# A change to a kernel

A Trainium2 kernel in raw Bass. Each change is traced through the code before it is run; then its result is given, and at the end why.

## The inputs

From the reference program:

~~~python
D_MODEL = 1024
BATCH = 1
SEQ = 512
DEPTH = 1
D_MIX = D_MODEL
HEAD_DIM = 64
ATTN_WIDTH = D_MIX // 2
CONV_WIDTH = D_MIX - ATTN_WIDTH
N_HEADS = ATTN_WIDTH // HEAD_DIM
N_KV_HEADS = 2
GQA_GROUP = N_HEADS // N_KV_HEADS
KV_WIDTH = N_KV_HEADS * HEAD_DIM
N_CONV_GROUPS = CONV_WIDTH // HEAD_DIM
WINDOW = 128
CONV_K = 3
IN_WIDTH = ATTN_WIDTH + 2 * KV_WIDTH + 3 * CONV_WIDTH
N_KEYS = 128
N_EXPERTS = N_KEYS * N_KEYS
PEER_HEADS = 8
PEER_TOPK = 16
D_KEY = 256
D_HALF = D_KEY // 2
PEER_CHUNK = 128
EPS = 1e-6
NEG = -1e30
DEPTH_2 = 2
N_MIXERS = 2
MLA_HEADS = 8
MLA_Q_LORA = 256
MLA_KV_LORA = 256
MLA_NOPE = 128
MLA_ROPE = 64
MLA_V = 128
ROPE_THETA = 10000.0
Q_BLOCK = 128
HGRN_HEADS = 8
HGRN_DK = D_MODEL // HGRN_HEADS
HGRN_DV = D_MODEL // HGRN_HEADS
HGRN_CHUNK = 64
D_FF = ((8 * D_MODEL // 3 + 255) // 256) * 256
D_PLE = 256
LN_EPS = 1e-5
RMS_EPS = 1e-6
DEEPNORM_ALPHA = (2 * DEPTH_2) ** 0.25
DEEPNORM_BETA = (8 * DEPTH_2) ** -0.25
_drawn_inputs = setup_inputs
def setup_inputs(seed=0):
    out = dict(first_inputs(seed))
    for name, value in second_inputs(seed + 1).items():
        if name != "x":
            out[name + "_2"] = value
    return out
def setup_inputs(seed=0):
    import zlib
    import numpy as np
    out = dict(_drawn_inputs(seed))
    spreads = {}
    factors = {'norm1_g': 3.454,
     'b_in': 3.007,
     'attn_sinks': 8.0,
     'attn_out_g': 5.021,
     'conv_out_g': 5.349,
     'b_out': 4.044,
     'norm2_g': 4.016,
     'final_g': 3.237,
     'mla_q_norm_2': 8.0,
     'mla_kv_norm_2': 8.0,
     'hgrn_lb_logits_2': 8.0,
     'hgrn_out_norm_2': 5.839}
    for name, (base, spread) in spreads.items():
        noise = np.random.default_rng([zlib.crc32(name.encode()), seed]).standard_normal(out[name].shape)
        drawn = base * np.exp(spread * noise) if base else spread * noise
        out[name] = __import__('jax').numpy.asarray(drawn.astype(out[name].dtype))
    for name, factor in factors.items():
        out[name] = (out[name] * factor).astype(out[name].dtype)
    return out
~~~

## The kernel

This version passes the check below. Parts that the changes do not touch are left out, as marked.

~~~python
import numpy as np
import concourse.bass as bass
from concourse import mybir
from contextlib import ExitStack
F32 = mybir.dt.float32
F32R = mybir.dt.float32r
U32 = mybir.dt.uint32
I32 = mybir.dt.int32
ALU = mybir.AluOpType
ACT = mybir.ActivationFunctionType
AX = mybir.AxisListType.X
PLANES = 74
# ... lines 13 to 15 left out
KC = D // P
TB = T // P
RING = 4
SPLIT = 2
BLOCKS = 8
HEADS = 8
# ... lines 22 to 37 left out
for _i in range(2):
    if _i:
        PARTS += [("hgrn", 32), ("hgrn_o", 8)]
    PARTS += [(f"ffn_in{_i}", 2 * FF), (f"ffn_down{_i}", 24), (f"ple_gate{_i}", 8), (f"ple_proj{_i}", 2)]
FIRST = {}
NTILES = 0
for _name, _n in PARTS:
    FIRST[_name] = NTILES
    NTILES += _n
PRODUCTS = [("w_in", 19), ("w_out", 8), ("w_query", 16), ("keys", 16), ("up", NKEY)]
PRODUCTS += [("dqkv", 6), ("uq", 16), ("uv", 8), ("uk", 8), ("w_o", 8), ("ffn_in0", 2 * FF), ("ffn_down0", 8),
             ("ple_gate0", 8), ("ple_proj0", 8), ("hgrn", 32), ("hgrn_o", 8), ("ffn_in1", 2 * FF),
             ("ffn_down1", 8), ("ple_gate1", 8), ("ple_proj1", 8)]
PROD = {}
_p = 0
for _name, _n in PRODUCTS:
    PROD[_name] = _p
# ... lines 55 to 59 left out
for _q in range(2):
    EASED[PROD["uv"] + 8 + _q] = 2 + PROD["uv"] + (PROD["uv"] + _q) % 2 + 1
# ... lines 62 to 67 left out
SPLITS = [("norm1", 8), ("mix", 8), ("norm2", 8), ("x_mla", 8), ("cq", 2), ("ckv", 2), ("o_mla", 8), ("mix0", 8),
          ("ff0", FF), ("ffn0", 8), ("p0", 2), ("x_hgrn", 8), ("o_hgrn", 8), ("mix1", 8), ("ff1", FF), ("ffn1", 8),
          ("p1", 2)]
SPL = {}
_n0 = 0
for _name, _n in SPLITS:
    SPL[_name] = _n0
    _n0 += _n
PARTS_AT = dict(mixed=(32, 36), norm1=(0, 8), mix=(0, 8), norm2=(0, 8), x_mla=(0, 8),
                cq=(32, 36), ckv=(34, 38),
                o_mla=(24, 32), mix0=(0, 8), ff0=(22, 44), ffn0=(22, 30), p0=(58, 60), x_hgrn=(0, 8),
                o_hgrn=(56, 64), mix1=(0, 8), ff1=(22, 44), ffn1=(22, 30), p1=(58, 60))
# ... lines 80 to 92 left out
def build(nc, stream, ada_w, x_in, params, positions, ple_in, out, gate_map, gelu_map):
    with ExitStack() as ctx:
        def sb(name, shape, dt=F32):
            return ctx.enter_context(nc.sbuf_tensor(name, shape, dt))
        def sem(name):
            return ctx.enter_context(nc.semaphore(name))
        ps = ctx.enter_context(nc.psum_tensor("ps", [P, 8, T], F32))
        ring = [sb(f"ring{i}", [P, BLOCKS, P]) for i in range(RING)]
        whi = [sb(f"whi{i}", [P, BLOCKS, P], F32R) for i in range(SPLIT)]
        wlo = [sb(f"wlo{i}", [P, BLOCKS, P], F32R) for i in range(SPLIT)]
        X = sb("X", [P, KC, T])
        def overlay(name, first, n, dt):
            with nc.sbuf_tensor(f"{name}_before", [P, first, T], dt) if first else ExitStack():
                with nc.sbuf_tensor(name, [P, n, T], dt) as t:
                    return t
        parts = {name: [overlay(f"{name}_{side}", first, n, F32R) for side, first in zip(("hi", "lo"), PARTS_AT[name])]
# ... lines 109 to 127 left out
        dec = sb("dec", [P, HEADS, NCH])
# ... lines 129 to 133 left out
        whi_ready = sem("whi_ready")
        split_begun = sem("split_begun")
        hi_ready = sem("hi_ready")
        lo_ready = sem("lo_ready")
        tiles_started = sem("tiles_started")
        product_ready = sem("product_ready")
        bank_free = sem("bank_free")
# ... lines 141 to 193 left out
        ff_ready = sem("ff_ready")
        p_loaded = sem("p_loaded")
        forget_in = sem("forget_in")
        log_ready = sem("log_ready")
        cum_ready = sem("cum_ready")
        decay_in = sem("decay_in")
        decay_ready = sem("decay_ready")
        khat_ready = sem("khat_ready")
        kt_ready = sem("kt_ready")
# ... lines 203 to 208 stand in the diff
        hrstd_ready = sem("hrstd_ready")
        gap_ready = sem("gap_ready")
        gap_exp = sem("gap_exp")
        level_ready = sem("level_ready")
        pair_ready = sem("pair_ready")
        masked_ready = sem("masked_ready")
        intra_ready = sem("intra_ready")
        intra_taken = sem("intra_taken")
        delta_ready = sem("delta_ready")
        state_ready = sem("state_ready")
        gated_ready = sem("gated_ready")
# ... lines 220 to 237 left out
        ADA_FIRST, ADA_RING, ADA_ROWS = 24, 0, (56, 58)
        ADA_BANKS = ((7, 1), (6, 5))
        def ada_group(g):
            first = ADA_FIRST + 8 * g if g < 4 else ADA_RING + 8 * ((g - 4) % 3)
            view = A[:, first:first + 8, :].rearrange("p (k a) t -> p k (a t)", a=2)
# ... lines 243 to 265 left out
        HQ, HLF, HK, HVF, HG, HKH, HKT, HV, HGT, HE, HM, HMASK = 16, 18, 20, 22, 24, 26, 27, 28, 30, 32, 44, 46
        HSTATE, HO, HSQ, HRS = 48, 52, 54, 55
        FORGET, VALUE, OUT_GATE, QUERY = range(4)
        SLOTS = 8
        def two(first, h):
            return plane(first + h % 2)
        def states(h, c):
            first = HSTATE + 2 * (h % 2) + c // 4
            return A[:, first, c % 4 * P:c % 4 * P + P]
        def hi(name, j):
            return parts[name][0][:, j, :]
        def lo(name, j):
            return parts[name][1][:, j, :]
        NORM = {}
        NORM.update(norm1=(68, 72), heads=(68, 16), norm2=(68, 72), final=(68, 72),
                    cq=(68, 72), ckv=(68, 73), mix0=(68, 72), ffn0=(68, 72), mix1=(68, 72),
                    ffn1=(68, 72))
        AFTER = {"mix0": "mla", "ffn0": "ffn0", "mix1": "hgrn", "ffn1": "ffn1"}
# ... lines 284 to 290 left out
        RES = {"w_out": 0, "peer": 8, "mla": 16, "ffn0": 24, "ple0": 32, "hgrn": 40, "ffn1": 48, "ple1": 56}
# ... lines 292 to 294 left out
        def _(pe):
            mm = nc.tensor.matmul
            def tile_in(tile, i=0):
                pe.wait_ge(split_ready, i + tile + 1)
                return whi[tile % SPLIT], wlo[tile % SPLIT]
            def three(out_, left, right, start, stop):
                (lh, ll), (rh, rl) = left, right
                first = mm(out_, lh, rh, start=start, stop=False)
                mm(out_, lh, rl, start=False, stop=False)
                return first, mm(out_, ll, rh, start=False, stop=stop)
            def by_token(tiles, operand, kb, p0):
                pe.wait_ge(bank_free, 2 + p0)
                for k in range(kb):
                    wh, wl = tile_in(FIRST[tiles] + k)
                    pe.wait_ge(lo_ready, SPL[operand] + k + 1)
                    for j in range(2 * TB):
                        r, f = slice(j // 2 * P, j // 2 * P + P), slice(j % 2 * 4, j % 2 * 4 + 4)
                        right = tuple(x[:, f, :].rearrange("p b n -> p (b n)") for x in (wh, wl))
                        begun, last = three(ps[:, j, :], (hi(operand, k)[:, r], lo(operand, k)[:, r]), right, k == 0,
                                            k == kb - 1)
                        if j == 0:
# ... lines 316 to 322 stand in the diff
                n = dict(PRODUCTS)[name] if count is None else count
                body = max(SPLIT, 2 * pad // 8)
                per = body * 8 // pad
                def some(t0, p0, i, np_, eased={}):
                    for q in range(np_):
                        p = p0 + q
                        pe.wait_ge(bank_free, i * per + eased.get(p, p + 1))
                        for b in range(kb):
                            s, w = divmod(q * pad + b, 8)
                            if w == 0:
                                tile_in(t0 + s, i * body)
                            wh, wl = (x[(t0 + s) % SPLIT][:, w, :] for x in (whi, wlo))
                            if p == p_first:
                                pe.wait_ge(lo_ready, SPL[operand] + b + 1)
                            begun, last = three(ps[:, p % 2, :], (wh, wl), (hi(operand, b), lo(operand, b)), b == 0,
                                                b == kb - 1)
                            if w == 0:
                                begun.then_inc(tiles_started, 1)
                        last.then_inc(product_ready, 1)
                loops = n // per
                if mean_of:
                    def mean(j, i=0):
# ... lines 345 to 351 stand in the diff
                    with pe.Fori(2, loops) as i:
                        some(t0, p0, i, per)
                        mean(-2, i)
                        mean(-1, i)
                    mean(KC - 2)
                    mean(KC - 1).then_inc(mean_ready, 1)
                elif loops > 1:
                    with pe.Fori(0, loops) as i:
                        some(t0, p0, i, per)
                    if n > loops * per:
                        some(t0 + loops * body, p0 + loops * per, 0, n - loops * per)
                else:
                    some(t0, p0, 0, n, EASED)
# ... lines 365 to 383 left out
            def ada_sum(g):
                part = g // 2
                tiles, loaded, value = ada_group(g)
                pe.wait_ge(loaded, value)
                for k in range(4):
                    c = 4 * (g % 2) + k
                    for a, bank in enumerate(ADA_BANKS[part == 1]):
                        last = mm(ps[0:1, bank, :], cs[:, c:c + 1], tiles[:, k, a * T:(a + 1) * T], start=c == 0,
# ... lines 392 to 413 left out
            linear("w_in", "norm1", count=18)
            linear("w_in", "norm1", tiles="w_v", first=18, count=1)
            pe.wait_ge(consts_ready, 1)
            def win_scores(u):
# ... lines 418 to 420 left out
                lo = P if n == 0 else 0
                for g in range(4):
                    h = kv * 4 + WIN_ORDER[g]
                    r = slice(64 * (h % 2), 64 * (h % 2) + 64)
                    last = mm(ps[:, 2 + g // 2, (g % 2) * 256 + lo:(g % 2) * 256 + 256],
                              A[r, PQ + h // 2, n * P:(n + 1) * P], A[r, PKD + kv, (n - 1) * P + lo:(n + 1) * P],
                              start=True, stop=True)
                last.then_inc(scores_ready, 1)
            pe.wait_ge(bank_free, 2 + PROD["w_in"] + 6)
            win_scores(0)
            for u in range(UNITS):
# ... lines 432 to 434 left out
                if u == 0:
                    pe.wait_ge(bank_free, 2 + PROD["w_in"] + 19)
# ... lines 437 to 440 left out
                elif u % 2 == 0:
# ... lines 442 to 448 left out
                for g in range(4):
                    for kb in kbs:
                        i = g * 2 + kb
                        last = nc.tensor.transpose(ps[:, 4 + i // 4, (i % 4) * P:(i % 4) * P + P],
                                                   pv[:, g, kb * P:(kb + 1) * P], ident[:])
# ... lines 454 to 460 left out
                for g in range(4):
                    h = WIN_ORDER[g]
                    for kb in kbs:
                        t0 = (n - 1 + kb) * P
                        last = mm(ps[64 * (h % 2):64 * (h % 2) + 64, 6, (h // 2) * P:(h // 2) * P + P],
                                  A[:, PV, t0 + kv * 64:t0 + kv * 64 + 64], ptv[:, g * 2 + kb, :],
                                  start=kb == kbs[0], stop=kb == 1)
# ... lines 468 to 472 left out
            linear("w_out", "mix")
            sums("norm2")
            linear("w_query", "norm2")
            for t in range(2):
                tile_in(FIRST["keys"] + t)
                raw = ring[(FIRST["keys"] + t) % RING]
                for tb in range(TB):
                    for f in range(2):
                        p = PROD["keys"] + t * 8 + tb * 2 + f
                        pe.wait_ge(bank_free, p + 1)
                        if t == 0 and tb == 0:
                            pe.wait_ge(bank_free, 2 + PROD["w_query"] + 16)
                        for j in range(4):
# ... lines 486 to 488 left out
                            if tb == 0 and f == 0 and j == 0:
                                last.then_inc(tiles_started, 1)
                        last.then_inc(product_ready, 1)
            ps_gates = ps[:, 6:8, :].rearrange("p b (t i) -> p b t i", t=4)
            def up_step(t, i, s, k):
                p = PROD["up"] + t + s
                if k == 0:
                    tile_in(FIRST["up"] + t + s, i * 2)
                    pe.wait_ge(bank_free, i * 2 + p + 1)
                wh, wl = (x[(FIRST["up"] + t + s) % SPLIT][:, k, :] for x in (whi, wlo))
                begun, last = three(ps[:, p % 2, :], (wh, wl), (hi("norm2", k), lo("norm2", k)), k == 0, k == KC - 1)
                if k == 0:
                    begun.then_inc(tiles_started, 1)
                if k == KC - 1:
                    last.then_inc(product_ready, 1)
            def expert_up(first, n):
                def pair(i):
                    for s in range(2):
                        for k in range(KC):
                            up_step(first, i, s, k)
# ... lines 509 to 539 left out
            pe.wait_ge(bank_free, 2 + PROD["up"] + NKEY)
            pe.wait_ge(gate_bank_free, 2 + P)
            pe.wait_ge(route_taken, TB)
            def expert_down(n0, i=0):
                for s in range(4):
                    n = n0 + s
                    t = FIRST["down"] + n
                    wh, wl = tile_in(t, i * 4)
                    pe.wait_ge(mixed_lo, i * 4 + n + 1)
                    for d in range(8):
                        begun, last = three(ps[:, d, :], (wh[:, d, :], wl[:, d, :]), (hi("mixed", s), lo("mixed", s)),
                                            n == 0, n == NKEY - 1)
                        if d == 0:
                            begun.then_inc(tiles_started, 1)
# ... lines 554 to 561 left out
            linear("dqkv", "x_mla")
            sums("cq")
            sums("ckv")
            linear("uq", "cq", kb=2)
            by_token("uv", "ckv", 2, PROD["uv"])
            linear("uk", "ckv", kb=2)
            pe.wait_ge(bank_free, 2 + PROD["uk"] + 8)
# ... lines 569 to 581 left out
            for m in range(16):
# ... lines 583 to 588 left out
                for g in range(2):
                    for kb in range(n + 1):
                        last = nc.tensor.transpose(ps[:, 4 + g, kb * P:(kb + 1) * P], pv[:, g, kb * P:(kb + 1) * P],
# ... lines 592 to 595 left out
                for g in range(2):
                    for kb in range(n + 1):
                        last = mm(ps[:, 6, g * P:(g + 1) * P], A[:, VM + 2 * pair + g, kb * P:(kb + 1) * P],
                                  A[:, MPT[m % 2] + g, kb * P:(kb + 1) * P], start=kb == 0, stop=kb == n)
                last.then_inc(o_ready, 1)
            linear("w_o", "o_mla", mean_of="mla")
            sums("mix0")
            def ffn_and_ple(i):
                linear(f"ffn_in{i}", f"mix{i}")
                linear(f"ffn_down{i}", f"ff{i}", kb=FF, mean_of=f"ffn{i}")
                sums(f"ffn{i}")
                linear(f"ple_gate{i}", f"ffn{i}")
                linear(f"ple_proj{i}", f"p{i}", kb=2)
            ffn_and_ple(0)
            def hgrn_linear(h, s):
                part, half = divmod(s, 2)
                t, p = FIRST["hgrn"] + 4 * h + part, PROD["hgrn"] + 4 * h + part
                for k in range(4 * half, 4 * half + 4):
                    if k == 0:
                        tile_in(t)
                        pe.wait_ge(bank_free, p + 1)
                    if h == 0 and part == 0:
                        pe.wait_ge(lo_ready, SPL["x_hgrn"] + k + 1)
                    wh, wl = (x[t % SPLIT][:, k, :] for x in (whi, wlo))
                    begun, last = three(ps[:, p % 2, :], (wh, wl), (hi("x_hgrn", k), lo("x_hgrn", k)), k == 0,
                                        k == KC - 1)
                    if k == 0:
                        begun.then_inc(tiles_started, 1)
                    if k == KC - 1:
                        last.then_inc(product_ready, 1)
# ... lines 626 to 630 left out
            def hgrn_pairs(h, lv):
                u = h * (LEVELS + 1) + lv
                if lv < LEVELS:
                    pe.wait_ge(level_ready, h * LEVELS + lv + 1)
                    k_ap = q_ap = plane(HM + (h * LEVELS + lv) % 2)
                else:
                    k_ap, q_ap = two(HK, h), two(HQ, h)
# ... lines 638 to 651 left out
            def hgrn_out(h):
                pe.wait_ge(masked_ready, (LEVELS + 1) * (h + 1))
                if h:
                    pe.wait_ge(intra_taken, h)
                for tb in range(TB):
                    r = slice(tb * P, (tb + 1) * P)
                    mm(ps[:, 4, r], two(HV, h)[:, r], two(HMASK, h)[:, r], start=tb == 0, stop=False,
                       skip_group_check=True)
                for c in range(1, NCH):
                    pe.wait_ge(state_ready, (NCH - 1) * h + c)
                    r = slice(c * CH, (c + 1) * CH)
# ... lines 663 to 673 stand in the diff
                        if s == 2:
                            pe.wait_ge(hsq_ready, c + 1)
                            if b < HEADS:
                                pe.wait_ge(vt_taken, b + 1)
                            mm(ps[:, 2, :], ones[:], plane(HSQ), start=True, stop=True).then_inc(hsum_ready, 1)
                    if 0 <= b < HEADS:
                        if s == 0:
                            pe.wait_ge(khat_ready, b + 1)
                            if b >= 2:
                                pe.wait_ge(hroot_ready, b - 1)
                            hgrn_turn(2, plane(HKH)).then_inc(kt_ready, 1)
                        if s == 1:
                            pe.wait_ge(bank_free, 2 + PROD["hgrn"] + 4 * b + VALUE + 1)
                            pe.wait_ge(kt_taken, b + 1)
                            hgrn_turn(2, plane(HVF)).then_inc(vt_ready, 1)
                        if s == 2:
                            pe.wait_ge(vt_taken, b + 1)
                            hgrn_delta(b, 0)
# ... lines 692 to 698 stand in the diff
        def _(act):
            fn = nc.scalar.activation
            def take(name, j, out_, func=ACT.Copy, **kw):
                p = PROD[name] + j
                act.wait_ge(product_ready, p + 1)
                fn(out_, ps[:, p % 2, :], func, **kw).then_inc(bank_free, 1)
            def norm(name, src, ready, width, eps):
                k = SUMMED[name]
                g = NUMBER[name]
                fn(early_root[:, g:g + 1], ones[:, 0:1], ACT.Sqrt)
# ... lines 709 to 718 left out
            def high(name, src, ready, func=ACT.Copy, **kw):
                for j in range(dict(SPLITS)[name]):
                    ready(j)
                    fn(hi(name, j), src(j), func, **{k: x(j) for k, x in kw.items()}).then_inc(hi_ready, 1)
# ... lines 723 to 728 left out
            act.sem_inc(bank_free, 2)
            act.sem_inc(gate_bank_free, 2)
            act.wait_ge(params_loaded, 16)
            fn(cs[:], col("c", 0, 8), ACT.Silu).then_inc(silu_ready, 1)
# ... lines 733 to 742 left out
            for j in range(18):
                take("w_in", j, plane(PQ + j), ACT.Identity, bias=col("b_in", j))
            take("w_in", 18, plane(VT), ACT.Identity, bias=col("b_v"))
            def attention(base, n_units, exps, turned_out, o_out, extra=lambda u: None, first=lambda: None):
                for u in range(n_units):
                    if u == 0:
                        exps(0)
                        first()
# ... lines 751 to 760 left out
            def win_exps(u):
                n, kv = divmod(u, 2)
                lo = P if n == 0 else 0
# ... lines 764 to 768 left out
                for g in range(4):
                    last = fn(pv[:, g, lo:2 * P], ps[:, 2 + g // 2, (g % 2) * 256 + lo:(g % 2) * 256 + 256], ACT.Exp,
# ... lines 771 to 794 left out
            for j in range(KC):
                take("w_out", j, plane(PQ + j), ACT.Identity, bias=col("b_out", j))
# ... lines 797 to 800 left out
            for j in range(16):
                take("w_query", j, plane(STAGE + j))
            for t in range(2):
                for tb in range(TB):
                    for f in range(2):
                        take("keys", t * 8 + tb * 2 + f, plane(SCORES + 4 * tb + 2 * t + f))
            def gelu_one(n0, s, i=0, waits=True):
                n, p = n0 + s, PROD["up"] + n0 + s
                if waits:
                    act.wait_ge(gelu_stored[s], i * 16 + 16 * (n // 2))
                act.wait_ge(product_ready, i * 2 + p + 1)
                fn(plane(GELU + s), ps[:, p % 2, :], ACT.Gelu).then_inc(bank_free, 1)
                act.wait_ge(bank_free, i * 2 + 2 + p + 1)
# ... lines 814 to 826 left out
            for tb in range(TB):
# ... lines 828 to 838 left out
                if tb == 0:
                    act.wait_ge(bank_free, 2 + PROD["keys"] + 16)
# ... lines 841 to 863 left out
            def high_mixed(n, i=0, load=True):
                act.wait_ge(mixed_ready, i * 8 + n + 1)
                if n >= 4:
                    act.wait_ge(tiles_started, i * 8 + FIRST["down"] + n - 2)
                fn(hi("mixed", n % 4), plane(UR + n % 8), ACT.Copy).then_inc(mixed_hi, 1)
# ... lines 869 to 905 left out
            for j in range(6):
                take("dqkv", j, plane(DOWN + j))
            norm("cq", lambda j: plane(DOWN + j), lambda j: act.wait_ge(bank_free, 2 + PROD["dqkv"] + j + 1), 256, 1e-6)
            norm("ckv", lambda j: plane(DOWN + 2 + j), lambda j: act.wait_ge(bank_free, 2 + PROD["dqkv"] + 2 + j + 1), 256,
# ... lines 910 to 912 left out
            for j in range(16):
                take("uq", j, plane(QN + j))
            def take_values(name, at, first):
                for j in range(2 * TB):
                    act.wait_ge(product_ready, PROD[name] + at + j + 1)
                    fn(A[:, first + 4 * (j % 2):first + 4 * (j % 2) + 4, j // 2 * P:j // 2 * P + P],
                       ps[:, j, :].rearrange("p (h e) -> p h e", h=4), ACT.Copy).then_inc(bank_free, 1)
            take_values("uv", 0, VM)
            for j in range(8):
                take("uk", j, plane(KN + j))
# ... lines 923 to 941 left out
            for j in range(KC):
                take("w_o", j, plane(TMPO + j))
            def layer_norm(name, g, b):
# ... lines 945 to 949 left out
                for j in range(KC):
                    act.wait_ge(lo_ready, SPL[name] + j + 1)
                    fn(X[:, j, :], X[:, j, :], ACT.Identity, bias=bias[j]).then_inc(h_ready, 1)
            def ffn_and_ple(f):
# ... lines 954 to 956 left out
                with act.Fori(0, FF // 2) as i:
                    for j in range(2):
                        p = PROD[f"ffn_in{f}"] + 2 * j
                        act.wait_ge(product_ready, i * 4 + p + 1)
                        fn(plane(SG + j), ps[:, p % 2, :], ACT.Silu).then_inc(bank_free, 1)
                        act.wait_ge(product_ready, i * 4 + p + 2)
                        fn(plane(UU + j), ps[:, (p + 1) % 2, :], ACT.Copy).then_inc(bank_free, 1)
# ... lines 964 to 966 left out
                for j in range(KC):
                    take(f"ffn_down{f}", j, plane(TMPD + j))
                layer_norm(f"ffn{f}", "ln_ffn_g", "ln_ffn_b")
                high(f"p{f}", lambda j: plane(PRAW + j), lambda j: act.wait_ge(p_loaded, 16 * (f + 1)))
                for j in range(KC):
                    take(f"ple_gate{f}", j, plane(TMPG + j), ACT.Sigmoid)
                for j in range(KC):
                    take(f"ple_proj{f}", j, plane(TMPP + j))
            ffn_and_ple(0)
            high("x_hgrn", lambda j: X[:, j, :], lambda j: act.wait_ge(residual_ready, RES["ple0"] + j + 1))
            for i in range(HEADS + 3):
                a, b, c, d = i, i - 1, i - 2, i - 3
                if 0 <= b < HEADS:
# ... lines 980 to 985 stand in the diff
                    fn(plane(HKT), ps[:, 2, :], ACT.Copy).then_inc(kt_taken, 1)
                if 0 <= c < HEADS:
                    act.wait_ge(intra_ready, c + 1)
                    if c >= 2:
                        act.wait_ge(lo_ready, SPL["o_hgrn"] + c - 1)
                    fn(two(HO, c), ps[:, 4, :], ACT.Copy)
                    if c:
                        act.wait_ge(hsum_ready, c)
                    fn(plane(HSQ), ps[:, 4, :], ACT.Square).then_inc(hsq_ready, 1)
                    act.sem_inc(intra_taken, 1)
                if 0 <= b < HEADS:
# ... lines 997 to 999 left out
                    fn(two(HV, b), ps[:, 2, :], ACT.Copy).then_inc(vt_taken, 1)
                if 0 <= d < HEADS:
                    act.wait_ge(gated_ready, d + 1)
                    fn(hi("o_hgrn", d), two(HO, d), ACT.Copy).then_inc(hi_ready, 1)
                if a < HEADS:
                    p = PROD["hgrn"] + 4 * a + FORGET
                    act.wait_ge(product_ready, p + 1)
# ... lines 1007 to 1009 left out
                    fn(two(HLF, a), ps[:, p % 2, :], ACT.Sigmoid)
                    fn(two(HK, a), ps[:, p % 2, :], ACT.Sigmoid, scale=-1.0).then_inc(bank_free, 1)
                if 0 <= c < HEADS:
                    act.wait_ge(hsum_ready, c + 1)
                    if c:
                        act.wait_ge(gated_ready, c)
                    fn(plane(HRS), ps[:, 2, :], ACT.Sqrt, scale=1.0 / P, bias=eps_col[1e-6]).then_inc(hroot_ready, 1)
                if a < HEADS:
                    act.wait_ge(forget_in, a + 1)
                    fn(two(HLF, a), two(HLF, a), ACT.Ln).then_inc(log_ready, 1)
                    if a:
                        act.wait_ge(vt_ready, a)
                    take("hgrn", 4 * a + VALUE, plane(HVF))
                    act.wait_ge(cum_ready, a + 1)
                    fn(two(HLF, a), two(HG, a), ACT.Exp).then_inc(decay_ready, 1)
                    act.wait_ge(decay_in, a + 1)
                    fn(plane(HKH), plane(HKH), ACT.Exp).then_inc(decay_ready, 1)
                    ends = two(HG, a).rearrange("p (c t) -> p c t", c=NCH)[:, :, CH - 1]
                    if a:
                        act.wait_ge(state_ready, (NCH - 1) * a)
                    fn(dec[:, a, :], ends, ACT.Exp).then_inc(decay_ready, 1)
                    for lv in range(LEVELS):
                        e = a * LEVELS + lv
# ... lines 1033 to 1041 stand in the diff
        @block.vector
        def _(dve):
            v = nc.vector
            own = Steps(dve, dve_step)
            def taken(name, j):
                dve.wait_ge(bank_free, 2 + PROD[name] + j + 1)
            def inverse(name):
                dve.wait_ge(root_ready, NUMBER[name] + 1)
                r = A[0:32 if name in PACKED else P, NORM[name][1], :]
                v.reciprocal(r, r).then_inc(rstd_ready, 1)
# ... lines 1052 to 1060 left out
            def low(name, j, src, shift=None):
                dve.wait_ge(hi_ready, SPL[name] + j + 1)
                h = hi(name, j).bitcast(F32)
                if shift is None:
                    ins = v.tensor_tensor(lo(name, j), src, h, ALU.subtract)
                else:
                    ins = v.scalar_tensor_tensor(out=lo(name, j), in0=src, scalar=shift, in1=h, op0=ALU.add,
                                                 op1=ALU.subtract)
                ins.then_inc(lo_ready, 1)
# ... lines 1070 to 1082 left out
            t0, t1, t2 = small[:, 32:40], small[:, 40:48], small[:, 48:56]
            own.do(v.tensor_tensor(t0, lb0, lb1, ALU.max))
            own.wait()
            own.do(v.tensor_tensor(t1, lb0, t0, ALU.subtract))
            v.tensor_tensor(t2, lb1, t0, ALU.subtract).then_inc(lb_in, 1)
            own.wait()
            dve.wait_ge(lb_exp, 1)
            own.do(v.tensor_tensor(t0, t1, t2, ALU.add))
            own.wait()
            own.do(v.reciprocal(t0, t0))
            own.wait()
            own.do(v.tensor_tensor(t1, t1, t0, ALU.mult))
            own.do(v.tensor_tensor(t2, t2, t0, ALU.mult))
# ... lines 1096 to 1118 left out
            def win_shift(u):
                n, kv = divmod(u, 2)
                lo = P if n == 0 else 0
                dve.wait_ge(scores_ready, u + 1)
                s = ps[:, 2:4, :].rearrange("p b (h k) -> p (b h) k", h=2)[:, :, lo:2 * P]
                own.do(v.scalar_tensor_tensor(out=s, in0=s, scalar=HD ** -0.5,
                                              in1=win_mask[:, lo:2 * P].unsqueeze(1).broadcast_to([P, 4, 2 * P - lo]),
# ... lines 1126 to 1133 left out
            def win_probs(u):
                n, kv = divmod(u, 2)
                lo = P if n == 0 else 0
# ... lines 1137 to 1141 left out
                pv = A[:, PROBS[u % 2]:PROBS[u % 2] + 2, :].rearrange("p a (h k) -> p (a h) k", h=2)[:, :, lo:2 * P]
                v.tensor_tensor(pv, pv, sm(u, 12, 4).unsqueeze(2).broadcast_to([P, 4, 2 * P - lo]), ALU.mult)\
# ... lines 1144 to 1180 left out
            for j in range(KC):
                taken("w_out", j)
# ... lines 1183 to 1202 left out
            def top_half(tb, h, k):
# ... lines 1204 to 1208 left out
                elif k == 1:
                    own.do(v.max_index(best_i[:, h, 0:8], best[:, h, 0:8], s[:, h, :]))
                elif k == 2:
                    own.do(v.match_replace(out=s[:, h, :], in_to_replace=best[:, h, 0:8], in_values=s[:, h, :],
                                           imm_value=LOWEST))
                elif k == 3:
# ... lines 1215 to 1217 left out
            def top_halves(tb):
                s = scores_of(tb).rearrange("p (h n) -> p h n", h=16)
                taken("keys", 8 + tb * 2 + 1)
# ... lines 1221 to 1294 left out
            for tb in range(TB):
                route(tb)
                dve.wait_ge(route_taken, tb + 1)
                if tb + 1 < TB:
                    taken("keys", 8 + tb * 2 + 3)
# ... lines 1300 to 1335 left out
            def low_mixed(n, i=0):
                dve.wait_ge(mixed_hi, i * 8 + n + 1)
                v.tensor_tensor(lo("mixed", n % 4), plane(UR + n % 8), hi("mixed", n % 4).bitcast(F32), ALU.subtract)\
# ... lines 1339 to 1364 left out
            for name, first in (("cq", CQN), ("ckv", CKN)):
                for j in range(2):
                    low(name, j, plane(first + j))
# ... lines 1368 to 1374 left out
            taken("dqkv", 5)
            rope(DOWN + 4, DOWN + 5, 1)
            taken("uq", 15)
# ... lines 1378 to 1404 left out
            def residual(stage, tmp):
                for j in range(KC):
                    taken(stage, j)
# ... lines 1408 to 1420 left out
            def ffn_and_ple(f):
                layer_norm(f"mix{f}", "ln_mix_g", "ln_mix_b")
                ff_hi, ff_lo = parts[f"ff{f}"]
                with dve.Fori(0, FF // 2) as i:
                    for j in range(2):
                        dve.wait_ge(bank_free, i * 4 + 2 + PROD[f"ffn_in{f}"] + 2 * j + 2)
                        v.tensor_tensor(gated[:, j, :], plane(SG + j), plane(UU + j), ALU.mult).then_inc(ff_ready, 1)
                        dve.wait_ge(hi_ready, i * 2 + SPL[f"ff{f}"] + j + 1)
                        v.tensor_tensor(ff_lo[:, bass.ds(i * 2 + j, 1), :], gated[:, j:j + 1, :],
                                        ff_hi[:, bass.ds(i * 2 + j, 1), :].bitcast(F32), ALU.subtract)\
                            .then_inc(lo_ready, 1)
# ... lines 1432 to 1437 left out
                def add_ple(j):
                    taken(f"ple_proj{f}", j)
# ... lines 1440 to 1445 left out
            def by_level(ap, lv):
                return ap.rearrange("p (b two m) -> p b two m", two=2, m=2 ** lv)
            def by_block(ap):
                return ap.rearrange("p (b t) -> p b t", b=TB)
            def forget(h):
                taken("hgrn", 4 * h + FORGET)
                lf, k = two(HLF, h), two(HK, h)
# ... lines 1453 to 1457 left out
            def cumulate(h):
                dve.wait_ge(log_ready, h + 1)
                if h >= 2:
                    dve.wait_ge(gap_ready, LEVELS * (h - 1))
                v.tensor_tensor_scan(two(HG, h), scan_keep[:], two(HLF, h), 0.0, ALU.mult, ALU.add)\
                    .then_inc(cum_ready, 1)
            def to_end(h):
                dve.wait_ge(cum_ready, h + 1)
                if h:
                    dve.wait_ge(kt_ready, h)
                g4 = two(HG, h).rearrange("p (c t) -> p c t", c=NCH)
                v.tensor_tensor(plane(HKH).rearrange("p (c t) -> p c t", c=NCH),
                                g4[:, :, CH - 1:CH].broadcast_to([P, NCH, CH]), g4, ALU.subtract).then_inc(decay_in, 1)
            def decayed_key(h):
                dve.wait_ge(decay_ready, 3 * h + 2)
                v.tensor_tensor(plane(HKH), plane(HKH), two(HK, h), ALU.mult).then_inc(khat_ready, 1)
            def decayed_query(h):
                own.do(v.tensor_tensor(two(HLF, h), two(HLF, h), two(HQ, h), ALU.mult))
            def make_level(h, lv):
                e = h * LEVELS + lv
                if lv == 0:
                    taken("hgrn", 4 * h + QUERY)
                dve.wait_ge(gap_exp, e + 1)
                if e >= 2:
                    dve.wait_ge(pair_ready, (e - 2) // LEVELS * (LEVELS + 1) + (e - 2) % LEVELS + 1)
                m, x = by_level(plane(HM + e % 2), lv), by_level(plane(HE + e % (2 * LEVELS)), lv)
                v.tensor_tensor(m[:, :, 1, :], x[:, :, 1, :], by_level(two(HQ, h), lv)[:, :, 1, :], ALU.mult)
                v.tensor_tensor(m[:, :, 0, :], x[:, :, 0, :], by_level(two(HK, h), lv)[:, :, 0, :], ALU.mult)\
                    .then_inc(level_ready, 1)
            def keep_pairs(h, lv):
                u = h * (LEVELS + 1) + lv
                mask = level_mask[:, lv, :] if lv < LEVELS else ident[:]
                dve.wait_ge(pair_ready, u + 1)
                pairs, kept = by_block(ps[:, 6 + u % 2, :]), by_block(two(HMASK, h))
                if lv == 0:
                    if h >= 2:
                        dve.wait_ge(intra_ready, h - 1)
                    ins = v.tensor_tensor(kept, pairs, mask.unsqueeze(1).broadcast_to([P, TB, P]), ALU.mult)
                else:
                    dve.wait_ge(masked_ready, u)
                    ins = v.copy_predicated(kept, mask.bitcast(U32).unsqueeze(1).broadcast_to([P, TB, P]), pairs)
                ins.then_inc(masked_ready, 1)
# ... lines 1500 to 1508 left out
                    else:
                        dve.wait_ge(state_ready, (NCH - 1) * h + c)
                        v.scalar_tensor_tensor(out=states(h, c), in0=states(h, c - 1), scalar=dec[:, h, c:c + 1], in1=d,
                                               op0=ALU.mult, op1=ALU.add).then_inc(state_ready, 1)
            def invert_root(h):
                dve.wait_ge(hroot_ready, h + 1)
                v.reciprocal(plane(HRS), plane(HRS)).then_inc(hrstd_ready, 1)
            def normed(h):
                dve.wait_ge(hrstd_ready, h + 1)
# ... lines 1518 to 1524 stand in the diff
                a, b, c, d = i, i - 1, i - 2, i - 3
                if 0 <= d < HEADS:
                    gate_output(d)
                if 0 <= b < HEADS:
                    make_level(b, 0)
                    make_level(b, 1)
                    decayed_query(b)
                if 0 <= d < HEADS:
                    low("o_hgrn", d, two(HO, d))
# ... lines 1534 to 1566 stand in the diff
        def _(pool):
            g = nc.gpsimd
            own = Steps(pool, pool_step)
            def select(ap, op, fill, base, pattern, mult):
                own.wait()
                own.do(g.affine_select(out=ap, in_=ap, compare_op=op, fill=fill, base=base, pattern=pattern,
                                       channel_multiplier=mult))
            own.do(g.memset(pick_halves[:], 0.0))
            own.do(g.memset(ident[:], 0.0))
            own.do(g.memset(win_mask[:], 0.0))
# ... lines 1577 to 1590 left out
            for lv in range(LEVELS):
                m = 2 ** lv
                nb = P // (2 * m)
                second = level_mask[:, lv, :].rearrange("p (b two m) -> p b two m", two=2, m=m)[:, :, 1, :]
# ... lines 1595 to 1600 left out
            def split(slot, n, i=0):
                raw, h, rest = ring[slot], whi[slot % SPLIT], wlo[slot % SPLIT]
                pool.wait_ge(weights_loaded[slot], i * 16 + 16 * (n // RING + 1))
                if n >= SPLIT:
                    pool.wait_ge(tiles_started, i * RING + n - SPLIT + 2)
# ... lines 1606 to 1618 left out
            split_tiles(RING, FIRST["hgrn"] + 2)
            def gaps(h, lv):
                e = h * LEVELS + lv
                m = 2 ** lv
                gv = two(HG, h).rearrange("p (b two m) -> p b two m", two=2, m=m)
                xv = plane(HE + e % (2 * LEVELS)).rearrange("p (b two m) -> p b two m", two=2, m=m)
# ... lines 1625 to 1627 left out
            for h in range(HEADS):
                n = FIRST["hgrn"] + 4 * h + 2
# ... lines 1630 to 1634 left out
                for lv in range(3):
                    gaps(h, lv)
                split((n + 2) % RING, n + 2)
                for lv in range(3, LEVELS):
                    gaps(h, lv)
                split((n + 3) % RING, n + 3)
            split_tiles(FIRST["hgrn_o"] + 2, NTILES)
        @block.sync
        def _(sp):
            sp.dma_start(par[:], params).then_inc(params_loaded, 16)
            def load_ada(g):
                tiles, loaded, _ = ada_group(g)
                sp.dma_start(tiles, ada_w[4 * g:4 * g + 4].rearrange("k p n -> p k n")).then_inc(loaded, 16)
# ... lines 1648 to 1664 left out
            refills(RING, FIRST["w_out"] + RING)
            sp.wait_ge(product_ready, PROD["w_in"] + 19)
# ... lines 1667 to 1670 left out
            refills(FIRST["w_out"] + RING, FIRST["keys"] + RING)
            for t in range(2):
                sp.wait_ge(product_ready, PROD["keys"] + 8 * (t + 1))
                refill(FIRST["keys"] + RING + t)
            refills(FIRST["keys"] + RING + 2, NTILES)
# ... lines 1676 to 1690 left out
def kernel(**inputs):
# ... lines 1692 to 1709 left out
    w = a["mla_w_uq_2"][0].reshape(256, HEADS, 192)
    parts["uq"] = by_output(np.concatenate([w[:, :, 0:128].reshape(256, -1), w[:, :, 128:192].reshape(256, -1),
                                            w[:, :, np.r_[160:192, 128:160]].reshape(256, -1)], axis=1))
    w = a["mla_w_ukv_2"][0].reshape(256, HEADS, 256)
# ... lines 1714 to 1723 left out
    parts["hgrn"] = by_output(w.reshape(D, 4, HEADS, P)[:, (1, 2, 3, 0)].transpose(0, 2, 1, 3).reshape(D, -1))
    parts["hgrn_o"] = by_output(a["hgrn_w_o_2"][0])
# ... lines 1726 to 1756 left out
~~~

## The check

Each version is built for the chip and then run in the instruction-level simulator with its race detector on. The run must end, and the outputs must be finite and agree with the reference within bounds. A version can fail by a data race, a semaphore race, a deadlock, NaN or inf, wrong values, a read of memory that it has not written, or a refusal by the build. The simulator fills memory that was never written with NaN and refuses most reads of bytes that still belong to an earlier tile.

## Change 1, to the kernel above

~~~diff
--- before.py
+++ after.py
@@ -203,6 +203,7 @@
         kt_taken = sem("kt_taken")
         vt_ready = sem("vt_ready")
         vt_taken = sem("vt_taken")
+        out_gate_ready = sem("out_gate_ready")
         hsq_ready = sem("hsq_ready")
         hsum_ready = sem("hsum_ready")
         hroot_ready = sem("hroot_ready")
@@ -316,7 +317,7 @@
                             begun.then_inc(tiles_started, 1)
                         if k == kb - 1:
                             last.then_inc(product_ready, 1)
-            def linear(name, operand, kb=8, tiles=None, first=0, count=None, mean_of=None):
+            def linear(name, operand, kb=8, tiles=None, first=0, count=None, mean_of=None, begun=False):
                 t0 = FIRST[tiles or name]
                 p0 = p_first = PROD[name] + first
                 pad = 8 * -(-kb // 8) if kb > 8 else kb
@@ -345,7 +346,8 @@
                         pe.wait_ge(residual_ready, i * per + RES[mean_of] + j + 1)
                         x = X[:, bass.ds(i * per + j, 1), :].rearrange("p a t -> p (a t)") if j < 0 else X[:, j, :]
                         return mm(ps[:, 4, :], ones[:], x, start=j == 0, stop=j == KC - 1)
-                    some(t0, p0, 0, per)
+                    if not begun:
+                        some(t0, p0, 0, per)
                     some(t0 + body, p0 + per, 0, per)
                     mean(0)
                     mean(1)
@@ -663,11 +665,31 @@
                     last = mm(ps[:, 4, r], states(h, c - 1), two(HLF, h)[:, r], start=False, stop=c == NCH - 1,
                               skip_group_check=True)
                 last.then_inc(intra_ready, 1)
+            def hgrn_o_part(q, k0, k1):
+                t, p = FIRST["hgrn_o"] + q, PROD["hgrn_o"] + q
+                for k in range(k0, k1):
+                    if k == 0:
+                        tile_in(t)
+                        pe.wait_ge(bank_free, p + 1)
+                    pe.wait_ge(lo_ready, SPL["o_hgrn"] + k + 1)
+                    wh, wl = (x[t % SPLIT][:, k, :] for x in (whi, wlo))
+                    begun, last = three(ps[:, p % 2, :], (wh, wl), (hi("o_hgrn", k), lo("o_hgrn", k)), k == 0,
+                                        k == KC - 1)
+                    if k == (KC - 1 if q else 0):
+                        begun.then_inc(tiles_started, 1)
+                    if k == KC - 1:
+                        last.then_inc(product_ready, 1)
+            TAIL = {(HEADS, 0): (0, 0, 2), (HEADS, 1): (0, 2, 3), (HEADS, 2): (0, 3, 4), (HEADS, 3): (0, 4, 5),
+                    (HEADS, 4): (1, 0, 2), (HEADS, 5): (1, 2, 3), (HEADS, 6): (1, 3, 4), (HEADS, 7): (1, 4, 5),
+                    (HEADS + 1, 0): (0, 5, 6), (HEADS + 1, 1): (1, 5, 6), (HEADS + 1, 3): (0, 6, 7),
+                    (HEADS + 1, 4): (1, 6, 7), (HEADS + 1, 5): (0, 7, 8), (HEADS + 1, 6): (1, 7, 8)}
             for i in range(HEADS + 2):
                 a, b, c = i, i - 1, i - 2
                 for s in range(SLOTS):
                     if a < HEADS:
                         hgrn_linear(a, s)
+                    elif (i, s) in TAIL:
+                        hgrn_o_part(*TAIL[i, s])
                     if c >= 0:
                         if s == 0:
                             hgrn_out(c)
@@ -692,7 +714,7 @@
                             hgrn_delta(b, 1)
                         if s >= 1:
                             hgrn_pairs(b, s - 1)
-            linear("hgrn_o", "o_hgrn", mean_of="hgrn")
+            linear("hgrn_o", "o_hgrn", mean_of="hgrn", begun=True)
             sums("mix1")
             ffn_and_ple(1)
         @block.scalar
@@ -980,6 +1002,8 @@
                     if b >= 2:
                         act.wait_ge(pair_ready, (LEVELS + 1) * (b - 1))
                     take("hgrn", 4 * b + QUERY, two(HQ, b), ACT.Silu)
+                    act.wait_ge(bank_free, 2 + PROD["hgrn"] + 4 * b + OUT_GATE + 1)
+                    fn(two(HGT, b), two(HGT, b), ACT.Silu).then_inc(out_gate_ready, 1)
                     act.wait_ge(kt_ready, b + 1)
                     if b:
                         act.wait_ge(delta_ready, 2 * b)
@@ -1033,9 +1057,10 @@
                         act.wait_ge(gap_ready, e + 1)
                         x = plane(HE + e % (2 * LEVELS))
                         fn(x, x, ACT.Exp).then_inc(gap_exp, 1)
-                    if a >= 2:
-                        act.wait_ge(gated_ready, a - 1)
-                    take("hgrn", 4 * a + OUT_GATE, two(HGT, a), ACT.Silu)
+                        if lv == 2:
+                            if a >= 2:
+                                act.wait_ge(gated_ready, a - 1)
+                            take("hgrn", 4 * a + OUT_GATE, two(HGT, a))
             for j in range(KC):
                 take("hgrn_o", j, plane(TMPO + j))
             ffn_and_ple(1)
@@ -1518,7 +1543,7 @@
                 own.do(v.scalar_tensor_tensor(out=two(HO, h), in0=two(HO, h), scalar=col("out_norm", h), in1=plane(HRS),
                                               op0=ALU.mult, op1=ALU.mult))
             def gate_output(h):
-                taken("hgrn", 4 * h + OUT_GATE)
+                dve.wait_ge(out_gate_ready, h + 1)
                 own.wait()
                 v.tensor_tensor(two(HO, h), two(HO, h), two(HGT, h), ALU.mult).then_inc(gated_ready, 1)
             for i in range(HEADS + 3):
@@ -1534,33 +1559,33 @@
                 if 0 <= b < HEADS:
                     keep_pairs(b, 0)
                     make_level(b, 2)
-                    keep_pairs(b, 1)
-                    make_level(b, 3)
                 if a < HEADS:
                     forget(a)
                 if 0 <= b < HEADS:
+                    keep_pairs(b, 1)
+                    make_level(b, 3)
                     keep_pairs(b, 2)
+                if a < HEADS:
+                    cumulate(a)
+                if 0 <= b < HEADS:
                     make_level(b, 4)
                     update_states(b, 0, 4)
                     keep_pairs(b, 3)
                     make_level(b, 5)
                 if a < HEADS:
-                    cumulate(a)
+                    to_end(a)
                 if 0 <= b < HEADS:
                     keep_pairs(b, 4)
                     update_states(b, 4, 7)
+                    keep_pairs(b, 5)
                 if a < HEADS:
-                    to_end(a)
-                if 0 <= b < HEADS:
-                    keep_pairs(b, 5)
+                    decayed_key(a)
                 if 0 <= c < HEADS:
                     invert_root(c)
                 if 0 <= b < HEADS:
                     keep_pairs(b, 6)
                 if 0 <= c < HEADS:
                     normed(c)
-                if a < HEADS:
-                    decayed_key(a)
             residual("hgrn_o", TMPO)
             ffn_and_ple(1)
         @block.gpsimd
~~~

### Trace

1. The hunks in order.
- New semaphore `out_gate_ready`.
- `linear` gains `begun=False`. In the `mean_of` branch, `if not begun` guards the first `some(t0, p0, 0, per)`.
- `hgrn_o_part` and `TAIL`: PE issues output products 0 and 1 of `hgrn_o` in pieces during i=8 and i=9. Touches banks p%2, `whi`/`wlo`, `tiles_started`, `lo_ready`, `bank_free` and `product_ready`.
- Final `linear("hgrn_o", ...)` gets `begun=True`.
- ACT: an in-place Silu on HGT(b) after the QUERY take, incrementing `out_gate_ready`.
- ACT: the OUT_GATE take becomes a plain copy and moves into the level loop at lv==2, with its `gated_ready` wait.
- DVE: `gate_output` waits on `out_gate_ready`.
- DVE: `forget`, `cumulate`, `to_end` and `decayed_key` move earlier in the iteration.

2. `TAIL` coverage. For q=0 the k ranges are 0-2, 2-3, 3-4, 4-5 at (8,0..3), then 5-6 at (9,0), 6-7 at (9,3), 7-8 at (9,5). For q=1 they are 0-2, 2-3, 3-4, 4-5 at (8,4..7), then (9,1), (9,4), (9,6). Each k appears once, start is at k=0 and stop at k=7. In `linear`, kb=8 gives pad=8, body=2, per=2, so the skipped `some` covers exactly p0 and p0+1. The next call is `some(t0 + 2, p0 + 2, 0, 2)`. It never meets `p == p_first`, so it has no `lo_ready` wait. PE already waited for `SPL["o_hgrn"] + 8` at (9,5), so the operand is complete. The inner `begun, last = three(...)` is local to `some` and does not rebind the parameter.

3. Two groups are open at once. Is one cleared by the other's first_mm? Products p and p+1 sit in different banks, 0 and 1. The Trainium skill (PSUM) limits the zero region to the bank holding the output. The printed interleaved matmuls use banks 2, 4, 6 and 7, and the transpose goes to bank 2. `hgrn_delta`'s bank is left out, but it already ran alongside `hgrn_linear`, whose groups in banks 0/1 also spanned two slots. No clearing between the groups.

4. Weight slots. Let F = `FIRST["hgrn_o"]`. `split` of tile n waits `tiles_started >= n - SPLIT + 2`, that is n. Tile F needs F: QUERY of head 7 starts at (7,6). Tile F+1 needs F+1, given by q=0 at k=0, at (8,0), after every matmul of the QUERY tile whose slot it takes. Tile F+2 takes tile F's slot and needs F+2. Under the usual rule, q=1 would raise this at (8,4), while q=0 still needs tile F until (9,5). The line `if k == (KC - 1 if q else 0)` delays it to q=1, k=7, at (9,6), after q=0's last matmul. The TensorE page says matmuls complete in program order, so the slot is free. Tile F+3 needs F+3, raised by product 2 after all of q=1. Increment totals stay one per tile.

5. Pool against PE. The last loop trip, h=7, has n=F-2, so it splits F after gaps 0..2 and F+1 after gaps 3..5. Split F+1 waits for (8,0); (8,0) needs tile F only. q=1's `tile_in` at (8,4) needs tile F+1, and nothing Pool does before that split depends on PE slots past (8,0) in the printed lines. The wait lines around `gaps` are left out, but the reuse distance of HE is two heads.

6. Banks and product counts. q=0 waits `bank_free >= p + 1`, meaning OUT_GATE of head 7 taken; q=1 needs QUERY of head 7 taken. OUT_GATE(7) is in ACT trip 7 at lv==2, behind `gated_ready >= 6`, raised by `gate_output(5)` at the start of DVE trip 8. DVE trip 7 needs PE only through (7,7), for `keep_pairs(6, 6)`. QUERY(7) opens ACT trip 8. No cycle. Product increments fall at (9,5) and (9,6), after hgrn's last at (7,7), so `product_ready` stays in order.

7. `lo_ready` waits against the tail. Low of head d is in DVE trip d+3.
- (8,0)-(8,3) need heads 0..4. Head 4 is DVE trip 7, based on `hsum` of PE trip 6 and ACT trip 7. It does not need PE trip 8.
- (9,0) needs head 5: DVE trip 8, where ACT trip 8 first needs `kt_ready` 8, `intra_ready` 7 and `vt_ready` 8, all from PE (8,0) and (8,1).
- (9,3) needs head 6: ACT trip 9 first needs `intra_ready` 8, which comes from `hgrn_out(7)` at (9,0).
- (9,5) needs head 7: `hsum` 8 at (9,2), then the root in ACT trip 9, `normed(7)` in DVE trip 9, and gate, high and low in trip 10. PE has already issued (9,2).

Had k=6 been put at (9,0) before `hgrn_out(7)`, a cycle would form; at slot 3 it does not.

8. Early OUT_GATE take. ACT trip a at lv==2 waits `gated_ready >= a - 1`, from `gate_output(a-2)` in DVE trip a+1, now before exps 3..5 of head a. Does DVE trip a need those exps? `make_level` in trip a is for head a-1, whose `gap_exp` values ended in ACT trip a-1. DVE trip a waits on ACT for head a only through `bank_free` (FORGET taken), `log_ready` and `decay_ready`, all issued before the level loop. `gate_output(a-2)` opens trip a+1 before `make_level(a, 0)`, and its `out_gate_ready >= a - 1` is met in ACT trip a-1. The OUT_GATE product itself completes at PE (a,5), which needs FORGET(a-1..a) banks already taken. `bank_free` order stays FORGET, VALUE, OUT_GATE, QUERY. No cycle.

9. HGT buffer. The take writes two(HGT, a). The Silu one trip later waits `2 + PROD["hgrn"] + 4b + 3`; only ACT's FIFO increments this count in the printed takes, and the third of head b is the OUT_GATE copy. Read-after-write is ordered. DVE reads after `out_gate_ready`. The next write of the slot, head b+2, waits `gated_ready >= b + 1`, after that read. SBUF fp32 in-place activation is an ordinary operand. LEVELS is 6 or so, since `make_level(b, 5)` exists, so lv==2 is reached.

10. DVE moves, trip a with b=a-1.
- `forget(a)` needs FORGET(a) taken: PE (a,1) product, plus ACT's `vt_ready` b+1 at (a,1), issued before pairs there. It does not need `keep_pairs(b, 1)`.
- `cumulate(a)` needs the Ln, behind the root, behind `hsum` at (a,2); PE reaches that with levels 0 and 1 and no more.
- `to_end(a)` has `cum_ready` and `kt_ready >= a`, from (a,0), guarding HKH.
- `decayed_key(a)` needs `decay_ready >= 3a + 2`; ACT needs VALUE at (a,3) and `decay_in`. The ends exp with its `state_ready` wait comes later and is not needed. HK was written by `forget`, ordered through `forget_in`, Ln and the exps. The body of `forget` is left out.
- `normed` still ends the trip and `gate_output` still does `own.wait()`.

11. Later reuse. `take("hgrn_o", 0, plane(TMPO))` waits for the product at (9,5), after PE's last HGRN read and after low of head 7. The two products finish no earlier relative to those than needed.

12. Nothing is left open in the printed lines. The riskiest new access is the reuse of tile F's split slot while two products are interleaved; `if k == (KC - 1 if q else 0)` closes it. The hidden waits in `split`, around `gaps` and in `hgrn_delta` leave a modest risk of a cycle. The forecast is a pass.

Verdict before the run: it passes the check (chance of passing: 87 in 100).

### Result

The version passed the check. It also gave the right result on a Trainium2 chip.

## Why change 1 passed

A near version failed with a data race:

~~~text
RaceCondition: Single-core race (core 0)
READ(whi1) without proper synchronization with prior op WRITE(whi1) which is Pool instruction #1004, but this READ is only synchronized with Pool instructions through #1003.
Prior Instruction I-13644 :  PL TensorScalarPtr out=[dt.float32r@whi1_set:[[1024, 128], [1, 1024]]] in=[dt.float32@ring3_set:[[1024, 128], [1, 1024]], 1, 0] op0=AluOpType.mult reverse0=False op1=AluOpType.add reverse1=False apply_transpose=False is_tensor_scalar_addr=False is_scalar_tensor_tensor=False is_tensor_tensor_scan=False negate_second_output=False  update:S[whi_ready]++1
[cut]
~~~

From that version to this one:

~~~diff
--- before.py
+++ after.py
@@ -676,5 +676,5 @@
                     begun, last = three(ps[:, p % 2, :], (wh, wl), (hi("o_hgrn", k), lo("o_hgrn", k)), k == 0,
                                         k == KC - 1)
-                    if k == 0:
+                    if k == (KC - 1 if q else 0):
                         begun.then_inc(tiles_started, 1)
                     if k == KC - 1:
~~~

The easiest thing to break was the reuse of a weight slot. With F = `FIRST["hgrn_o"]`, output products 0 and 1 are now interleaved, so tile F is read from (8,0) to (9,5) and tile F+1 from (8,4) to (9,6). Pool splits tile F+2 into tile F's slot once `pool.wait_ge(tiles_started, i * RING + n - SPLIT + 2)` is met, which is F+2 here. That count is correct only if the start of tile F+1 means that tile F is finished.

`if k == (KC - 1 if q else 0):` restores that meaning. Product 1 increments at its k=7, at (9,6), after product 0's last matmul at (9,5). The Trainium skill's TensorE page states that matmuls start and complete in program order.

The near version used `if k == 0:`, so the count reached F+2 at (8,4) while product 0 still had k=5, 6 and 7 to read. Its message shows a Pool write of `whi1` from `ring3` with a later read not ordered after it. The read is not named, but the one line that differs moves only the moment the count reaches F+2, which in the printed lines frees only the split of tile F+2; so the write is that split, and the read is one of those late pieces. The deciding rule, one start count standing for the previous tile being drained, comes from the code.

The trace in hindsight. The forecast was right. Step 4 decided it: it works through the count F+2, names the harm of raising it at (8,4), and closes it with the line that differs from the near version.

Step 10 is false in "PE reaches that with levels 0 and 1 and no more". `hgrn_pairs(b, s - 1)` issues level 0 at slot 1, and at slot 2 the `hsum_ready` matmul is issued before level 1, so only level 0 comes first. Its conclusion stands. Its "`normed` still ends the trip" is also wrong in the word still: before the change `decayed_key(a)` came after `normed(c)`, and only now is `normed` last; nothing in the argument rests on it.

Step 3 leaned on the passing code for the left-out bank of `hgrn_delta`. Step 5 left the waits of `gaps` open, and step 10 the body of `forget`. The pass settles these for the checker, and the chip run gave the right result.

To carry over. When two products that each hold a weight slot are interleaved, recheck every start count that the refilling engine takes as proof that the earlier tile is drained, and raise it only after the earlier tile's last read.
